# A change to a kernel

A Trainium2 kernel in raw Bass. Each change is traced through the code before it is run; then its result is given, and at the end why.

## The inputs

From the reference program:

~~~python
D_MODEL = 1024
BATCH = 1
SEQ = 256
DEPTH = 2
CHUNK = 64
N_A_LAYERS = DEPTH // 2
N_B_LAYERS = DEPTH - N_A_LAYERS
MIX_WIDTH = D_MODEL
MEM_TOKENS = 256
MEM_HEADS = 4
MEM_WIDTH = D_MODEL // 4
MEM_HEAD_DIM = MEM_WIDTH // MEM_HEADS
A_WIDTH = MIX_WIDTH - MEM_WIDTH
A_HEADS = 4
A_HEAD_DIM = A_WIDTH // A_HEADS
A_CONV = 4
B_HEAD_DIM = 64
B_HEADS = A_WIDTH // B_HEAD_DIM
B_WIDTH = B_HEADS * B_HEAD_DIM
BAND_CHUNKS = 9
BAND = BAND_CHUNKS * CHUNK
KV_PAD = BAND - CHUNK
MAX_REL = 128
REL_SIZE = MAX_REL + CHUNK
D_FF = ((8 * D_MODEL // 3 + 127) // 128) * 128
FFN_CONV = 3
A_IN = 4 * A_WIDTH + 2 * A_HEADS + MEM_WIDTH
B_IN = B_WIDTH + MEM_WIDTH
EPS = 1e-6
D_FF_2 = 2816
N_NORMS = 6
HEAD_DIM = 64
CONV_CH = 512
CONV_K = 31
SWA_HQ = 8
SWA_HKV = 2
SWA_G = SWA_HQ // SWA_HKV
WINDOW = 128
BLK = 128
FOX_H = 16
AB_IN = 2 * CONV_CH + SWA_HQ * HEAD_DIM + 2 * SWA_HKV * HEAD_DIM
AB_OUT = CONV_CH + SWA_HQ * HEAD_DIM
FOX_IN = 3 * FOX_H * HEAD_DIM + FOX_H
NEG = -1e30
def setup_inputs(seed=0):
    out = dict(first_inputs(seed))
    for name, value in second_inputs(seed + 1).items():
        if name != "x":
            out[name + "_2"] = value
    return out
def setup_inputs(seed=0):
    import zlib
    import numpy as np
    out = dict(_drawn_inputs(seed))
    spreads = {}
    factors = {'a_conv_b': 5.126, 'ffn_conv_b': 3.146, 'conv_ln_b_2': 3.628}
    for name, (base, spread) in spreads.items():
        noise = np.random.default_rng([zlib.crc32(name.encode()), seed]).standard_normal(out[name].shape)
        drawn = base * np.exp(spread * noise) if base else spread * noise
        out[name] = __import__('jax').numpy.asarray(drawn.astype(out[name].dtype))
    for name, factor in factors.items():
        out[name] = (out[name] * factor).astype(out[name].dtype)
    return out
~~~

## The kernel

This version passes the check below. Parts that the changes do not touch are left out, as marked.

~~~python
from contextlib import ExitStack
import concourse.bass as bass
from concourse import mybir
F32 = mybir.dt.float32
F32R = mybir.dt.float32r
BF16 = mybir.dt.bfloat16
ALU = mybir.AluOpType
ACT = mybir.ActivationFunctionType
AXX = mybir.AxisListType.X
P = 128
D = 1024
NCH = D // P
SEQ = 256
NTB = SEQ // P
HALF = 512
RING = 10
# ... lines 17 to 22 left out
FCH = DFF // P
A_WIDTH = 768
A_HEADS = 4
A_DH = A_WIDTH // A_HEADS
ACH = A_WIDTH // P
VA = A_DH + 1
DH = 64
# ... lines 30 to 34 left out
CONV_K = 31
# ... lines 36 to 38 left out
XW = 4 * (QUADS - 1) + SEQ
# ... lines 40 to 43 left out
CAUSAL = 3 * P
# ... lines 45 to 76 left out
ORDER = ["M0", "M1", "GQ", "VO0", "VO1", "VO2"] + [("ffn", 0)] + \
        ["VA", "VB"] + [("ffn", 1)] + [("ffn", 2)] + ["ABQ", "ABK", "GU0", "GU1"] + [("ffn", 3)] + [("ffn", 4)] + \
        ["FV0", "FVB", "FVA"] + [("ffn", 5)]
GI = {name: n for n, name in enumerate(ORDER)}
TI = {name: n for n, name in enumerate(g for g in ORDER if g not in
                                       ("VO0", "VO1", "VO2", "VA", "VB", "GU0", "GU1", "FVB", "FVA", "FV0"))}
OUT = {"a": (34, [6, 7, 0, 1, 2, 3, 4, 5], 2), "band": (128, [6, 7, 0, 1, 2, 3, 4, 5], 4),
       "swa": (282, [4, 5, 6, 7, 0, 1, 2, 3], 4), "fox": (446, [0, 1, 2, 3, 4, 5, 6, 7], 4)}
EVENTS = ["a", 0, "band", 1, 2, "swa", 3, 4, "fox", 5]
EV = {name: n for n, name in enumerate(EVENTS)}
POST = 4
FINAL = EV[1]
FREED = {}
# ... lines 90 to 123 left out
C_MIX, C_FFN, C_KV, C_FINAL, C_ACW, C_ACB, C_AHG = 0, 16, 32, 40, 48, 96, 108
C_NG2, C_LNG, C_LNB = 128, 224, 228
C_FCW = [256, 384]
C_FCB = [256 + 66, 384 + 66]
C_CW, C_CB = 512, 636
NORMS = {"a": (1, 1, 0, C_MIX), 0: (2, 2, 1, C_FFN), "kv": (3, 3, 2, C_KV), "band": (3, 4, 2, C_MIX + 8), "kv2": (3, 5, 2, C_KV),
# ... lines 130 to 155 left out
def build(nc, x, mem, norm_mix_g, norm_ffn_g, a_w_in, a_gate_b, a_conv_w, a_conv_b, a_head_g, a_w_out,
# ... lines 157 to 161 left out
    with ctx:
        def sb(name, shape, dt=F32):
            return ctx.enter_context(nc.sbuf_tensor(name, shape, dt))
        def sem(name):
            return ctx.enter_context(nc.semaphore(name))
        w_hi = sb("w_hi", [P, RING, SLOTE], F32R)
        with nc.sbuf_tensor("raw", [P, RING, SLOTE], F32) as raw:
# ... lines 169 to 172 left out
        with nc.sbuf_tensor("tk", [P, NTB, HALF], F32) as tk:
            pass
        hid_even = sb("hid_even", [P, 2, 2, SEQ], F32R)
        with nc.sbuf_tensor("stack_b", [P, 2 * HALF], F32) as stack_b:
# ... lines 177 to 179 left out
        with nc.sbuf_tensor("post_g", [P, D], F32) as post_g:
# ... lines 181 to 190 left out
        ident = sb("ident", [P, P])
# ... lines 192 to 210 left out
        emm = sb("emm", [P, NTB, A_HEADS])
        small = sb("small", [P, 2, 12])
        tap_w = sb("tap_w", [P, CCH, 4, QUADS])
        fold = sb("fold", [P, GRP])
# ... lines 215 to 220 stand in the diff
        with nc.sbuf_tensor("rowf", [P, CAUSAL], F32R) as rowf:
            pass
        misc = sb("misc", [P, 4 * CAUSAL])
        with nc.sbuf_tensor("aux", [P, B_HEADS * CAUSAL], F32) as aux:
# ... lines 225 to 232 left out
        e_sb = [aux[:, 3072:3072 + CAUSAL], aux[:, 3072 + CAUSAL:3840],
                tk[:, 0, 0:CAUSAL], tk[:, 1, 0:CAUSAL]]
# ... lines 235 to 276 left out
        conv_gate = [cv[:, 2 + b, :] for b in range(NTB)]
# ... lines 278 to 281 left out
        def act_part(part, c, b):
            return act_parts[:, part, c, b * P:(b + 1) * P]
# ... lines 284 to 306 left out
        bank = [two[j // 2][:, j % 2 * 512:(j % 2 + 1) * 512] for j in range(8)]
# ... lines 308 to 314 left out
        pj, tb, st = bank[4:6], bank[6:8], bank[3]
        num_at = [bank[6], bank[2], bank[6], bank[7]]
        def hm_turned(b, c):
            return (tb if c >= 3 else pj)[b][:, c % 3 * P:(c % 3 + 1) * P]
        place, before = {}, {}
        for phase, ways in WAYS.items():
            for n, way in enumerate(ways):
                earlier = [k for k in range(n) if ways[k] == way]
                place[PAIR0[phase] + n] = two[way]
                before[PAIR0[phase] + n] = PAIR0[phase] + earlier[-1] + 1 if earlier else 0
        landed = [sem(f"landed{r}") for r in range(RING)]
        hi_done = sem("hi_done")
        lo_done = sem("lo_done")
        w_tm = sem("w_tm")
        w_dn = sem("w_dn")
        pj_full = [sem(f"pj_full{b}") for b in range(NTB)]
        pj_free = [sem(f"pj_free{b}") for b in range(NTB)]
        t_full = [sem(f"t_full{b}") for b in range(NTB)]
        t_free = [sem(f"t_free{b}") for b in range(NTB)]
        acc_full = sem("acc_full")
        xt_full = sem("xt_full")
        ah = sem("ah")
        al = sem("al")
# ... lines 338 to 342 left out
        sq_h = sem("sq_h")
# ... lines 344 to 435 left out
        cv_std = sem("cv_std")
        cv_z = sem("cv_z")
        cv_silu = sem("cv_silu")
# ... lines 439 to 444 stand in the diff
        stored = sem("stored")
        block = ctx.enter_context(nc.Block())
        def cols(c0, c=0, n=1):
            return par[:, c0 + c:c0 + c + n]
        @block.sync
        def _(sp):
            def slot_free(t):
                if t < RING:
                    return
                kind, n = FREED[t - RING]
                sp.wait_ge({"tm": w_tm, "pj": pj_full[1], "gu": gu_full, "fp": fp_full, "dn": w_dn, "acc": acc_full}[kind], n)
# ... lines 456 to 469 left out
            def ffn(f, w_gate, g0, w_up, u0, w_down, between=None):
                gv, uv = by_rows(w_gate), by_rows(w_up)
                for i in range(4):
                    t = FFN_AT[f] + i
                    slot_free(t)
                    dst = raw[:, t % RING, 0:2 * HALF].rearrange("p (k n) -> p k n", k=2)
                    sp.dma_start(dst[:, :, 0:FW], gv[:, 2 * i:2 * i + 2, g0:g0 + FW]).then_inc(landed[t % RING], 16)
                    sp.dma_start(dst[:, :, FW:2 * FW], uv[:, 2 * i:2 * i + 2, u0:u0 + FW]).then_inc(landed[t % RING], 16)
# ... lines 478 to 493 left out
            for half in range(2):
                sp.dma_start(mem_tok[:, 0, half * HALF:(half + 1) * HALF],
                             mem[0, 0:P, half * HALF:(half + 1) * HALF]).then_inc(mem_in[half], 16)
# ... lines 497 to 525 left out
            def load_relb(h):
                sp.wait_ge(acc_full, 4 * EV["a"] + 4)
# ... lines 528 to 546 left out
            for j in range(2):
                for i in range(4):
                    t = GROUPS[f"GU{j}"][0] + i
                    slot_free(t)
                    dst = raw[:, t % RING, 0:2 * HALF].rearrange("p (k n) -> p k n", k=2)
# ... lines 552 to 571 left out
            for b in range(NTB):
                for half in range(2):
                    sp.wait_ge(x_upd, 4 * EV[5] + 2 * b + half + 1)
                    sp.dma_start(out[0, b * P:(b + 1) * P, half * HALF:(half + 1) * HALF],
                                 x_tok[:, b, half * HALF:(half + 1) * HALF]).then_inc(stored, 16)
            sp.wait_ge(stored, 16 * 4)
        @block.gpsimd
        def _(pool):
            nc.gpsimd.memset(eps[:, 0:1], EPS)
            nc.gpsimd.memset(eps[:, 1:2], 4 * EPS)
            nc.gpsimd.memset(ident[:, :], 0.0).then_inc(ident_ready, 1)
# ... lines 583 to 638 left out
            pool.wait_ge(acc_full, 4 * EV["band"] + 4)
# ... lines 640 to 680 left out
            pool.wait_ge(w_dn, FREED[OUT["swa"][0] + 1][1])
# ... lines 682 to 686 left out
        def _(act):
            split = [0]
            def splits(upto):
                while split[0] <= min(upto, SLOTS - 1):
                    t = split[0]
                    act.wait_ge(landed[t % RING], LANDED[t])
                    n = slot_size(t)
                    nc.scalar.copy(w_hi[:, t % RING, 0:n], raw[:, t % RING, 0:n]).then_inc(hi_done, 1)
                    split[0] += 1
            def fetch_table(function):
                nc.scalar.activation(fetch[:, :], eps[:, 0:1], function)
            def moment_x(ni, b):
# ... lines 699 to 706 left out
                nc.scalar.activation(ssx[:, b:b + 1], ssx[:, b:b + 1], ACT.Sqrt, bias=eps[:, 0:1], scale=1.0 / D).then_inc(std_x, 1)
            def moment_h0(e, b):
                p, scale = e - POST, (1.0 if EVENTS[e] in OUT else 4.0) / D
                bias = eps[:, 0:1] if EVENTS[e] in OUT else eps[:, 1:2]
                act.wait_ge(acc_full, 4 * e + 2 * b + 1)
# ... lines 712 to 715 left out
            def moment_h1(e, b):
                p, scale = e - POST, (1.0 if EVENTS[e] in OUT else 4.0) / D
# ... lines 718 to 734 left out
            def arrive(e, key, table, tail=True):
                first = OUT[EVENTS[e]][0] + NCH if EVENTS[e] in OUT else FFN_AT[EVENTS[e]] + 6 * STEPS
                ni = NORMS[key][2]
                fetch_table(ACT.Sqrt)
                def second_block():
                    if e >= POST:
                        moment_h1(e, 1)
                    if e == FINAL:
                        moment_x(N_FINAL, 1)
                if e >= POST:
                    moment_h0(e, 0)
                    moment_h1(e, 0)
                    moment_h0(e, 1)
                if e == FINAL:
                    moment_x(N_FINAL, 0)
                normed_hi(key, 0, second_block)
                splits(first + 3)
                moment_x(ni, 0)
                normed_hi(key, 1)
                if not tail:
                    return
                moment_x(ni, 1)
                splits(first + 5)
                if table:
                    fetch_table(table)
            def rx_ready(key, b):
                act.wait_ge(rx_done, 2 * NORMS[key][2] + b + 1)
            def whole(name, b):
                act.wait_ge(pj_full[b], GI[name] + 1)
            def ffn(f, conv):
                first = FFN_AT[f]
                def silu(b):
                    whole(("ffn", f), b)
                    rx_ready(f, b)
                    nc.scalar.activation(gate_t[b], pj[b][:, 0:FW], ACT.Silu, scale=rx[:, b:b + 1]).then_inc(ff_ga[b], 1)
# ... lines 770 to 772 left out
                def take(b):
# ... lines 774 to 776 left out
                    nc.scalar.copy(gu_t[b][:, FW:2 * FW], pj[b][:, FW:2 * FW]).then_inc(pj_free[b], 1)
# ... lines 778 to 799 left out
                for s in range(1, STEPS):
# ... lines 801 to 806 left out
                    if conv:
                        if n > 1:
                            act.wait_ge(ff_act, n - 1)
                        for k in range(2):
                            c = 2 * s + k
                            ins = nc.scalar.activation(gate_cv_all[:, k, :], gate_all[:, k, :], ACT.Identity,
                                                       bias=cols(C_FCB[f], c), scale=cols(C_FCW[f] + 2 * FCH, c))
# ... lines 814 to 825 left out
                    if s == LAST:
                        act.wait_ge(w_dn, FREED[down_slots(f, LAST - 2) + 1][1])
# ... lines 828 to 835 left out
            def turned(name, dst, b, n):
                act.wait_ge(t_full[b], TI[name] + 1)
                nc.scalar.copy(dst, tb[b][:, 0:n * P].rearrange("p (k t) -> p k t", k=n)).then_inc(t_free[b], 1)
            def exps(phase, n):
                kind, h, _ = PAIRS[phase][n]
                g = PAIR0[phase] + n
                sm = small[:, g % 2, :]
                act.wait_ge(h_max, g + 1)
                if g >= 2:
                    act.wait_ge(h_pt, g - 1)
                for half in range(2):
                    src = place[g][:, half * 512:] if kind.startswith("mem") else \
                        (s_band if kind == "band" else s_sb)[:, g % 2, half * CAUSAL:]
                    for b, (lo, hi) in enumerate(cuts(kind)):
                        c = 2 * half + b
                        ins = nc.scalar.activation(p_sb[:, g % 2, half * 512 + lo:half * 512 + hi], src[:, lo:hi], ACT.Exp,
                                                   bias=sm[:, c:c + 1], scale=DH ** -0.5, accum_out=sm[:, 4 + c:5 + c])
                if kind == "swa":
                    ins = nc.scalar.activation(sm[:, 8:12], sm[:, 8:12], ACT.Exp)
                ins.then_inc(h_exp, 1)
            def pt_copy(phase, n):
                kind, _, _ = PAIRS[phase][n]
                g, w = PAIR0[phase] + n, width(kind)
                act.wait_ge(h_pt, g + 1)
                if g >= 2:
                    act.wait_ge(h_o, g - 1)
                nc.scalar.copy(pt_sb[:, g % 2, :].rearrange("p (a n) -> p a n", a=2)[:, :, 0:w],
                               place[g][:, :].rearrange("p (a n) -> p a n", a=2)[:, :, 0:w]).then_inc(h_ptc, 1)
            def o_hi(phase, n):
                g, (kind, _, c) = PAIR0[phase] + n, PAIRS[phase][n]
                act.wait_ge(h_o, g + 1)
                nc.scalar.copy(out_whole(kind, c, 0), place[g][:, 0:SEQ]).then_inc(h_ohi, 1)
# ... lines 868 to 878 left out
            def log_sigmoid(n, k):
                act.wait_ge(gates_z, n)
                nc.scalar.activation(lf_sb[:, :, 0:k], za_sb[:, :, 0:k], ACT.Exp, scale=-1.0).then_inc(gates_e, 1)
                act.wait_ge(gates_e, 2 * n - 1)
                nc.scalar.activation(za_sb[:, :, 0:k], lf_sb[:, :, 0:k], ACT.Ln, bias=1.0).then_inc(gates_e, 1)
            act.wait_ge(ident_ready, 1)
            fetch_table(ACT.Sqrt)
            def mem_hi(b, half):
                act.wait_ge(xt_full, 2 * b + half + 1)
                nc.scalar.copy(act_parts[:, 0, 4 * half:4 * half + 4, b * P:(b + 1) * P],
                               acc[b][half].rearrange("p (k t) -> p k t", k=4)).then_inc(ah, 4)
# ... lines 890 to 911 left out
            def take_vo(j, b):
                name = f"VO{j}"
                whole(name, b)
                if j == 0:
                    nc.scalar.activation(vaug[:, b, 0:2, 0:A_DH], pj[b][:, 0:2 * A_DH].rearrange("p (h e) -> p h e", h=2), ACT.Copy,
                                         scale=rx[:, b:b + 1])
# ... lines 918 to 924 left out
                ins.then_inc(pj_free[b], 1)
            def last_tap(name):
                act.wait_ge(fp_taken, PI[name] + 1)
                for m in range(2):
                    c = a_chunk(name) + m
                    ins = nc.scalar.activation(qk[:, c, :], raw_qk[:, m, :], ACT.Identity, bias=cols(C_ACB, c),
                                               scale=cols(C_ACW + 3 * 12, c))
# ... lines 932 to 936 left out
            def exp_decay(h):
                act.wait_ge(ml_x, h + 1)
                nc.scalar.activation(e_sb[h], p_sb[:, h % 2, 0:CAUSAL], ACT.Exp).then_inc(ml_e, 1)
# ... lines 940 to 956 left out
            nc.scalar.activation(emm[:, :, :], emm[:, :, :], ACT.Exp, scale=-1.0).then_inc(gates_em, 1)
# ... lines 958 to 986 left out
            for b in range(NTB):
                act.wait_ge(pj_free[b], GI["VO1"] + 1)
            nc.scalar.activation(o_gate[:, :, 0:SEQ], o_gate[:, :, 0:SEQ], ACT.Sigmoid).then_inc(gate_open, 1)
# ... lines 990 to 993 left out
            def head_squares(stage):
# ... lines 995 to 1003 left out
                nc.scalar.activation(small[:, 1, 4 * stage:4 * stage + 4], small[:, 0, 4 * stage:4 * stage + 4], ACT.Sqrt,
                                     bias=eps[:, 0:1], scale=1.0 / A_DH).then_inc(ml_std, 1)
            def heads_hi(stage):
                for b in range(NTB):
                    act.wait_ge(ml_t, 2 * stage + b + 1)
                    for c in range(3 * stage, 3 * stage + 3):
                        nc.scalar.activation(act_part(0, c, b), hm_turned(b, c), ACT.Copy, scale=cols(C_AHG, c)).then_inc(ml_yhi, 1)
# ... lines 1011 to 1016 left out
            arrive(EV["a"], 0, ACT.Silu)
            ffn(0, True)
            arrive(EV[0], "kv", None, tail=False)
            def take_v(name, b, at, n):
                whole(name, b)
                rx_ready("kv", b)
                to_values(b, at, 0, n).then_inc(pj_free[b], 1)
            def hi_chunk(key, c, b):
                nc.scalar.activation(act_part(0, c, b), acc[b][c // 4][:, c % 4 * P:(c % 4 + 1) * P], ACT.Copy,
                                     scale=cols(NORMS[key][3], c)).then_inc(ah, 1)
            def band_hi(b):
                if b == 0:
                    whole("VA", 0)
                for c in range(NCH):
                    if b and c % 4 == 0:
                        act.wait_ge(al, 16 * NORMS["kv"][1] + 8 * b + c + 4)
                    if b and c % 2 == 0:
                        act.wait_ge(w_tm, FREED[108 + c // 2][1]) if c < 6 else whole("VA", 1)
                    hi_chunk("band", c, b)
            def keys_hi(half):
                act.wait_ge(fp_full, PI["Q2"] + 1) if half else act.wait_ge(w_tm, FREED[PART_AT["Q2"]][1])
                for b in range(NTB):
                    for c in range(4 * half, 4 * half + 4):
                        hi_chunk("kv2", c, b)
            band_hi(0)
            splits(113)
            band_hi(1)
            moment_x(NORMS["kv"][2], 1)
            take_v("VA", 0, 0, HALF)
            splits(114)
            take_v("VA", 1, 0, HALF)
            splits(119)
            exps("band", 0)
            splits(122)
            pt_copy("band", 0)
            splits(123)
            o_hi("band", 0)
# ... lines 1054 to 1057 left out
            exps("band", 1)
# ... lines 1059 to 1062 left out
            exps("band", 2)
            splits(131)
            exps("band", 3)
            splits(132)
            pt_copy("band", 2)
            exps("band", 4)
# ... lines 1069 to 1078 left out
            exps("band", 5)
            splits(136)
            exps("band", 6)
            pt_copy("band", 5)
            splits(137)
            o_hi("band", 5)
            pt_copy("band", 6)
            exps("band", 7)
            splits(139)
            o_hi("band", 6)
            pt_copy("band", 7)
            splits(140)
            o_hi("band", 7)
            splits(141)
            arrive(EV["band"], 1, ACT.Silu)
# ... lines 1094 to 1105 stand in the diff
            def take_turned_u(c):
                act.wait_ge(u_full, c)
                nc.scalar.copy(cv[:, c, :], bank[2][:, 0:SEQ]).then_inc(u_taken[c], 1)
            def take_key(b):
                to_tkq("ABK", "swa", b, P)
                to_values(b, 0, P, P).then_inc(pj_free[b], 1)
            def conv_out(c):
                act.wait_ge(cv_pe, c + 1)
                nc.scalar.activation(cv[:, c, :], bank[4 + c][:, 0:SEQ], ACT.Identity, bias=cols(C_CB, c)).then_inc(cv_pe_out, 1)
            to_tkq("ABQ", "swa", 0).then_inc(pj_free[0], 1)
            splits(275)
            to_tkq("ABQ", "swa", 1).then_inc(pj_free[1], 1)
            splits(277)
            take_key(0)
            splits(278)
            take_key(1)
            splits(279)
# ... lines 1123 to 1148 stand in the diff
            o_hi("swa", 2)
            pt_copy("swa", 3)
            splits(289)
            o_hi("swa", 3)
# ... lines 1153 to 1160 left out
            nc.scalar.activation(rstd_c, bank[5][:, 0:SEQ], ACT.Sqrt, bias=eps[:, 0:1]).then_inc(cv_std, 1)
            for c in range(CCH):
                act.wait_ge(cv_z, c + 1)
                nc.scalar.activation(sqv[:, c, :], cv[:, c, :], ACT.Silu, bias=cols(C_LNB, c),
                                     scale=cols(C_LNG, c)).then_inc(cv_silu, 1)
# ... lines 1166 to 1168 left out
            arrive(EV["swa"], 3, ACT.Silu)
            ffn(3, False)
            arrive(EV[3], 4, ACT.Silu)
            ffn(4, False)
            arrive(EV[4], "fox", ACT.Exp)
            def take_values(name, at, b, n):
# ... lines 1175 to 1183 stand in the diff
            take_values("FVA", SEQ * 2, 0, NARROW)
            splits(432)
            take_values("FVA", SEQ * 2, 1, NARROW)
            splits(435)
# ... lines 1188 to 1204 stand in the diff
            for b in range(NTB):
                moment_h0(EV[5], b)
                moment_h1(EV[5], b)
        @block.vector
        def _(dve):
# ... lines 1210 to 1215 left out
            def splits(upto):
                while split[0] <= min(upto, SLOTS - 1):
                    t = split[0]
                    dve.wait_ge(hi_done, t + 1)
                    r, n = t % RING, slot_size(t)
                    nc.vector.tensor_tensor(w_lo[:, r, 0:n], raw[:, r, 0:n], w_hi[:, r, 0:n], ALU.subtract).then_inc(lo_done, 1)
                    split[0] += 1
            def root_x(ni, b):
                dve.wait_ge(std_x, 2 * ni + b + 1)
                nc.vector.reciprocal(rx[:, b:b + 1], ssx[:, b:b + 1]).then_inc(rx_done, 1)
            def rx_ready(key, b):
                dve.wait_ge(rx_done, 2 * NORMS[key][2] + b + 1)
            def normed_lo(key, b, halves=(0, 1)):
                idx, inst, ni, col = NORMS[key]
                for half in halves:
                    dve.wait_ge(ah, 16 * inst + 8 * b + 4 * half + 4)
                    for c in range(4 * half, 4 * half + 4):
                        nc.vector.scalar_tensor_tensor(out=act_part(1, c, b), in0=x_turned(idx, b, c),
                                                       scalar=cols(col, c), in1=act_part(0, c, b), op0=ALU.mult,
                                                       op1=ALU.subtract).then_inc(al, 1)
            def rows(half):
                return slice(half * HALF, (half + 1) * HALF)
            def gained(e, b, half):
# ... lines 1239 to 1245 stand in the diff
            def added(e, b):
                p = e - POST
                dve.wait_ge(std_h, 2 * p + b + 1)
                step(nc.vector.reciprocal(rs[:, b:b + 1], msh[:, b:b + 1]))
# ... lines 1250 to 1253 left out
            def residual(e, b):
                if e < POST:
                    for half in range(2):
                        dve.wait_ge(acc_full, 4 * e + 2 * b + half + 1)
# ... lines 1258 to 1272 left out
            def arrive(e, key, tail=True):
                first = OUT[EVENTS[e]][0] + NCH if EVENTS[e] in OUT else FFN_AT[EVENTS[e]] + 6 * STEPS
                ni = NORMS[key][2]
                residual(e, 0)
                if e == FINAL:
                    final_norm(0)
                if e < POST:
                    residual(e, 1)
                else:
                    gained(e, 1, 0)
                normed_lo(key, 0, [0])
                if e == FINAL:
                    final_norm(1)
                if e >= POST:
                    gained(e, 1, 1)
                    added(e, 1)
                normed_lo(key, 0, [1])
                splits(first + 3)
                root_x(ni, 0)
                normed_lo(key, 1)
                if not tail:
                    return
                root_x(ni, 1)
                splits(first + 5)
            def ffn(f, conv):
                first = FFN_AT[f]
                def gated(b):
                    dve.wait_ge(ff_ga[b], f + 1)
                    nc.vector.tensor_tensor(hid_t[b], pj[b][:, FW:2 * FW], gate_t[b], ALU.mult).then_inc(pj_free[b], 1)
# ... lines 1302 to 1322 left out
                def halves_sum(part, f, s, dst):
                    dve.wait_ge(ff_half[part], wide(f, s))
                    nc.vector.tensor_tensor(dst, wide_half(part, 0), half_sb[part], ALU.add).then_inc(ff_sum[part], 1)
# ... lines 1326 to 1379 left out
            def scores(phase, n):
# ... lines 1381 to 1388 left out
                else:
# ... lines 1390 to 1394 left out
                    for half in range(2):
                        bias = swab[:, n % 2, half * CAUSAL:(half + 1) * CAUSAL] if kind == "swa" else causal[:, :]
# ... lines 1397 to 1412 left out
            def probs(phase, n):
                kind, _, _ = PAIRS[phase][n]
                g = PAIR0[phase] + n
                sm = small[:, g % 2, :]
                dve.wait_ge(h_exp, g + 1)
                if kind == "swa":
                    step(nc.vector.tensor_tensor(sm[:, 4:8], sm[:, 4:8], sm[:, 8:12], ALU.add))
                step(nc.vector.reciprocal(sm[:, 4:8], sm[:, 4:8]))
                for half in range(2):
                    for b, (lo, hi) in enumerate(cuts(kind)):
                        p = p_sb[:, g % 2, half * 512 + lo:half * 512 + hi]
                        ins = nc.vector.tensor_scalar(p, p, sm[:, 4 + 2 * half + b:5 + 2 * half + b], None, ALU.mult)
                ins.then_inc(h_p, 1)
# ... lines 1426 to 1440 left out
            def gate_logits(name, key, b, lo, n, bias):
                dve.wait_ge(pj_full[b], GI[name] + 1)
# ... lines 1443 to 1445 left out
            def sigmoid_start(name, k, zcol):
                for b in range(NTB):
                    dve.wait_ge(pj_free[b], GI[name] + 1)
# ... lines 1449 to 1455 left out
            def take_mem(j, b):
                dve.wait_ge(pj_full[b], GI[f"M{j}"] + 1)
                nc.vector.tensor_copy(tk[:, b, 0:SEQ], pj[b][:, 0:SEQ])
                nc.vector.tensor_copy(mv[:, j, b, :], pj[b][:, SEQ:HALF]).then_inc(pj_free[b], 1)
            def mem_lo(b, half):
                dve.wait_ge(ah, 8 * b + 4 * half + 4)
# ... lines 1462 to 1494 left out
            def take_gq(b):
                gate_logits("GQ", "a", b, 0, GATES, gate_b[:, :])
                nc.vector.tensor_scalar(tk[:, b, 0:SEQ], pj[b][:, GATES:NARROW], rx[:, b:b + 1], None, ALU.mult).then_inc(pj_free[b], 1)
# ... lines 1498 to 1568 left out
            def heads_lo(stage):
                for b in range(NTB):
                    dve.wait_ge(ml_yhi, 6 * stage + 3 * b + 3)
                    for c in range(3 * stage, 3 * stage + 3):
                        nc.vector.scalar_tensor_tensor(out=act_part(1, c, b), in0=hm_turned(b, c), scalar=cols(C_AHG, c),
                                                       in1=act_part(0, c, b), op0=ALU.mult, op1=ALU.subtract).then_inc(ml_ylo, 1)
# ... lines 1575 to 1644 left out
            for b in range(NTB):
                dve.wait_ge(pj_free[b], GI["VO2"] + 1)
# ... lines 1647 to 1652 left out
            arrive(EV["a"], 0)
            ffn(0, True)
            arrive(EV[0], "kv", tail=False)
            def lo_chunk(key, c, b):
                nc.vector.scalar_tensor_tensor(out=act_part(1, c, b), in0=acc[b][c // 4][:, c % 4 * P:(c % 4 + 1) * P],
                                               scalar=cols(NORMS[key][3], c), in1=act_part(0, c, b), op0=ALU.mult,
# ... lines 1659 to 1666 stand in the diff
                    dve.wait_ge(ah, 16 * NORMS["kv2"][1] + 8 * half + 4 * b + 4)
                    for c in range(4 * half, 4 * half + 4):
                        lo_chunk("kv2", c, b)
            def take_part(name, src, dst):
                dve.wait_ge(fp_full, PI[name] + 1)
                nc.vector.tensor_tensor(dst, src.rearrange("p (k t) -> p k t", k=2), rstd2, ALU.mult).then_inc(fp_taken, 1)
# ... lines 1673 to 1677 left out
            root_x(NORMS["kv"][2], 1)
            splits(115)
            dve.wait_ge(rstd_ps, SPREAD.index("kv") + 1)
# ... lines 1681 to 1721 left out
            probs("band", 6)
# ... lines 1723 to 1725 left out
            probs("band", 7)
# ... lines 1727 to 1730 left out
            arrive(EV["band"], 1)
            ffn(1, True)
            arrive(EV[1], 2)
            ffn(2, False)
# ... lines 1735 to 1743 stand in the diff
            def take_turned_u(c):
                dve.wait_ge(u_full, c)
                nc.vector.tensor_copy(cv[:, c, :], bank[3][:, 0:SEQ]).then_inc(u_taken[c], 1)
            splits(275)
            turned("ABQ", qk[:, 0:4, :], 0, 0, 4).then_inc(t_free[0], 1)
            splits(277)
            turned("ABQ", qk[:, 0:4, :], 1, 0, 4).then_inc(t_free[1], 1)
            splits(278)
            for b in range(NTB):
# ... lines 1753 to 1785 stand in the diff
            for c in range(CCH):
                nc.vector.tensor_tensor(cv[:, c, :], cv[:, c, :], bank[4][:, 0:SEQ], ALU.subtract).then_inc(cv_c, 1)
            dve.wait_ge(cv_std, 1)
            step(nc.vector.reciprocal(rstd_c, rstd_c))
# ... lines 1790 to 1795 left out
            arrive(EV["swa"], 3)
            ffn(3, False)
            arrive(EV[3], 4)
            ffn(4, False)
            arrive(EV[4], "fox")
            def take_fvb(b):
                gate_logits("FVB", "fox", b, NARROW - FOX_H, FOX_H, fox_b[:, :])
                nc.vector.tensor_scalar(vtok[:, b, D - NARROW + FOX_H:D], pj[b][:, 0:NARROW - FOX_H], rx[:, b:b + 1], None,
                                        ALU.mult).then_inc(pj_free[b], 1)
# ... lines 1805 to 1842 left out
            for m in range(4):
# ... lines 1844 to 1849 left out
                    o_lo("fox", 2 * m - 1)
                if m < 3:
                    take_pair(m + 1, 0)
                probs("fox", 2 * m)
# ... lines 1854 to 1865 stand in the diff
                residual(EV[5], b)
        @block.tensor
        def _(pe):
            def mm(dst, a, w, start, stop):
                return nc.tensor.matmul(dst, a, w, start=start, stop=stop, skip_group_check=True)
# ... lines 1871 to 1875 left out
            def project(name, b, between=None):
                a, ns, n = GROUPS[name]
                per = NCH // ns
                if GI[name]:
                    pe.wait_ge(pj_free[b], GI[name])
                for k in range(NCH):
                    t = a + k // per
# ... lines 1883 to 1885 left out
                    if k % per == 0:
                        slot_ready(t)
                    hi, lo = whole_slot(t, per)
                    mm(pj[b][:, 0:n], act_part(0, k, b), hi[:, k % per, :], k == 0, False)
                    mm(pj[b][:, 0:n], act_part(0, k, b), lo[:, k % per, :], False, False)
                    ins = mm(pj[b][:, 0:n], act_part(1, k, b), hi[:, k % per, :], False, k == NCH - 1)
                    if b and k % per == per - 1 and k < NCH - 1:
                        ins.then_inc(w_tm, 1)
                ins.then_inc(pj_full[b], 1)
            def first_project(name, b, key, mid=None):
                a, ns, n = GROUPS[name]
                per, inst = NCH // ns, NORMS[key][1]
                if GI[name]:
                    pe.wait_ge(pj_free[b], GI[name])
                for k in range(NCH):
                    if k % per == 0:
                        slot_ready(a + k // per)
                    hi, lo = whole_slot(a + k // per, per)
                    pe.wait_ge(ah, 16 * inst + 8 * b + k + 1)
                    mm(pj[b][:, 0:n], act_part(0, k, b), hi[:, k % per, :], k == 0, False)
                    mm(pj[b][:, 0:n], act_part(0, k, b), lo[:, k % per, :], False, False)
                if mid:
                    mid()
                for k in range(NCH):
                    hi, lo = whole_slot(a + k // per, per)
                    pe.wait_ge(al, 16 * inst + 8 * b + k + 1)
                    ins = mm(pj[b][:, 0:n], act_part(1, k, b), hi[:, k % per, :], False, k == NCH - 1)
                    if b and k % per == per - 1 and k < NCH - 1:
                        ins.then_inc(w_tm, 1)
                ins.then_inc(pj_full[b], 1)
            def turn(name, b, n, src=None):
                pe.wait_ge(pj_free[b], GI[name] + 1)
                if TI[name]:
                    pe.wait_ge(t_free[b], TI[name])
                src = tk[:, b, :] if src is None else src
                for c in range(n):
                    ins = nc.tensor.transpose(tb[b][:, c * P:(c + 1) * P], src[:, c * P:(c + 1) * P], ident[:, :])
                ins.then_inc(t_full[b], 1)
            def turn_x(key, b):
                idx = NORMS[key][0]
                for half in range(2):
                    if idx == 1:
                        pe.wait_ge(x_in[b], 16)
                    elif idx - 2 == FINAL:
# ... lines 1930 to 1932 left out
                    for c in range(4 * half, 4 * half + 4):
                        ins = nc.tensor.transpose(x_turned(idx, b, c), x_tok[:, b, c * P:(c + 1) * P], ident[:, :])
                        if c == 0 and b == 0 and ahead(idx):
                            ins.then_inc(xt_full, 1)
                    ins.then_inc(xt_full, 1)
# ... lines 1938 to 1945 stand in the diff
                slot_ready(t)
                hi, lo = whole_slot(t, 4)
                for k in range(4):
                    c = 4 * i + k
                    if normed:
                        pe.wait_ge(ah, normed(c))
                        pe.wait_ge(al, normed(c))
                    for j in range(2):
                        d, w = dst[:, j * SEQ:(j + 1) * SEQ], slice(j * P, (j + 1) * P)
                        mm(d, hi[:, k, w], act_parts[:, 0, c, :], c == 0 and j == 0, False)
                        mm(d, hi[:, k, w], act_parts[:, 1, c, :], False, False)
                        ins = mm(d, lo[:, k, w], act_parts[:, 0, c, :], False, c == NCH - 1)
                ins.then_inc(fp_full if i else w_tm, 1)
            def ffn(f, conv):
                def turn_hid(b):
                    turn(("ffn", f), b, 4 if conv else 2, gu_t[b] if conv else hid_t[b])
                def gate_or_up(s, part):
# ... lines 1963 to 1971 left out
                    else:
                        pe.wait_ge(pj_free[part], GI[("ffn", f)] + 1)
                    for i in range(2):
                        t = gate_slots(f, s) + 2 * part + i
                        slot_ready(t)
                        hi, lo = whole_slot(t, 4)
# ... lines 1978 to 1989 left out
                        ins.then_inc(gu_full if i else w_tm, 1)
                def down(s, b, halves=(0, 1)):
# ... lines 1992 to 1997 left out
                    for half in halves:
                        for k in range(2):
                            t = down_slots(f, s) + k
                            slot_ready(t)
                            hi, lo = whole_slot(t, 2)
# ... lines 2003 to 2007 left out
                            if end:
                                ins.then_inc(acc_full, 1)
# ... lines 2010 to 2033 left out
            def out_chunk(phase, ready, i, b, halves=(0, 1), last=1):
# ... lines 2035 to 2038 left out
                hi, lo = whole_slot(t, 2)
# ... lines 2040 to 2042 left out
                for half in halves:
# ... lines 2044 to 2046 left out
                    if end:
                        ins.then_inc(acc_full, 1)
# ... lines 2049 to 2070 left out
            def scores(phase, n):
# ... lines 2072 to 2075 left out
                dst = [place[g][:, half * 512:(half + 1) * 512] for half in range(2)]
# ... lines 2077 to 2127 left out
            def all_taken(name, last_turn):
                for b in range(NTB):
                    pe.wait_ge(pj_free[b], GI[name] + 1)
# ... lines 2131 to 2138 left out
            def first_slot(b, i):
                a, ns, n = GROUPS["M0"]
                per = NCH // ns
                hi, lo = whole_slot(a + i, per)
# ... lines 2143 to 2152 left out
                if i == ns - 1:
                    ins.then_inc(pj_full[b], 1)
                elif b:
                    ins.then_inc(w_tm, 1)
# ... lines 2157 to 2209 left out
            def numerator(h):
# ... lines 2211 to 2217 left out
                dst = num_at[h]
                nc.tensor.matmul(dst[:, 0:VA], pt_sb[:, h % 2, 0:P], vaug[:, 0, h, :], start=True, stop=True, skip_group_check=True)
                nc.tensor.matmul(dst[:, VA:2 * VA], pt_sb[:, h % 2, P:2 * P], vaug[:, 0, h, :], start=True, stop=False, skip_group_check=True)
                nc.tensor.matmul(dst[:, VA:2 * VA], pt_sb[:, h % 2, 2 * P:3 * P], vaug[:, 1, h, :], start=False, stop=True,
                                 skip_group_check=True).then_inc(ml_num, 1)
            def turn_heads(stage):
                for b in range(NTB):
                    if stage:
                        pe.wait_ge(ml_h, 3 + b)
                    else:
                        pe.wait_ge(pj_free[b], GI["VO2"] + 1)
# ... lines 2229 to 2258 left out
            pe.wait_ge(pj_free[0], GI["VO0"] + 1)
# ... lines 2260 to 2265 left out
            pe.wait_ge(pj_free[1], GI["VO0"] + 1)
# ... lines 2267 to 2314 left out
            def band_normed(c):
                return 16 * NORMS["band"][1] + NCH + c + 1
            def keys_normed(c):
                return 16 * NORMS["kv2"][1] + 8 * (c // 4) + 4 + c % 4 + 1
            def band_part(name, dst, i):
                if i == 0 and name in ("Q2", "K0", "K1", "K2"):
                    pe.wait_ge(fp_taken, PI[name] - 1)
                part(name, dst, i, {"QM": band_normed, "K0": keys_normed}.get(name))
            def band_ready(c, b):
                pe.wait_ge(h_olo, PAIR0["band"] + (c - 6 if c >= 6 else c + 2) + 1)
            def band_out(i, b):
                if i == 0:
                    pe.wait_ge(h_olo, PAIR0["band"] + (6 if b else 3))
                out_chunk("band", band_ready, i, b)
            turn_x("kv", 0)
            first_project("VA", 0, "kv", lambda: turn_x("kv", 1))
            first_project("VA", 1, "kv")
            band_part("QM", bank[7], 0)
            band_part("QM", bank[7], 1)
            spread_rstd("kv", bank[6])
            pe.wait_ge(pj_free[0], GI["VA"] + 1)
            band_part("Q0", bank[4], 0)
            pe.wait_ge(fp_taken, PI["QM"] + 1)
            scores("band", 0)
            band_part("Q0", bank[4], 1)
            pe.wait_ge(pj_free[1], GI["VA"] + 1)
# ... lines 2341 to 2372 left out
            for b in range(NTB):
                pe.wait_ge(pj_free[b], GI["VB"] + 1)
# ... lines 2375 to 2399 left out
            def stack(i):
                for b in range(NTB):
                    pe.wait_ge(pj_free[b], GI["GU0"] + 1)
                for g in range(2):
# ... lines 2404 to 2407 left out
                    for b in range(NTB):
                        for r in range(4):
                            lo, hi = (0, CONV_K + P - r) if b == 0 else (CONV_K + P - r, XW)
# ... lines 2411 to 2415 left out
            def turn_u(c):
                for b in range(NTB):
                    pe.wait_ge(pj_free[b], GI[f"GU{c // 2}"] + 1)
# ... lines 2419 to 2423 left out
            def conv(c, q0=0, q1=QUADS):
# ... lines 2425 to 2430 left out
                if c < 2:
                    pe.wait_ge(pj_free[c], GI["GU1"] + 1)
                else:
                    pe.wait_ge(h_olo, PAIR0["swa"] + 3)
                for q in range(q0, q1):
                    for g in range(4):
                        ins = nc.tensor.matmul(bank[4 + c][GRP * g:GRP * g + GRP, 0:SEQ], tap_cols(c, g)[:, GRP * q:GRP * q + GRP],
                                               stacked(c, g)[:, 4 * q:4 * q + SEQ], start=q == 0, stop=q == QUADS - 1,
                                               skip_group_check=True)
# ... lines 2440 to 2515 left out
            def fox_part(m, which, i):
# ... lines 2517 to 2519 left out
                if i == 0 and m == 0:
                    pe.wait_ge(pj_free[which], GI["FVA"] + 1)
# ... lines 2522 to 2599 left out
~~~

## The check

Each version is built for the chip and then run in the instruction-level simulator with its race detector on. The run must end, and the outputs must be finite and agree with the reference within bounds. A version can fail by a data race, a semaphore race, a deadlock, NaN or inf, wrong values, a read of memory that it has not written, or a refusal by the build. The simulator fills memory that was never written with NaN and refuses most reads of bytes that still belong to an earlier tile.

## Change 1, to the kernel above

~~~diff
--- before.py
+++ after.py
@@ -215,6 +215,7 @@
         shift = sb("shift", [P, CONV_K + P])
         ssx = sb("ssx", [P, NTB])
         rx = sb("rx", [P, NTB])
+        half_rx = sb("half_rx", [P, NTB])
         ssh = sb("ssh", [P, NTB, 2])
         msh = sb("msh", [P, NTB])
         rs = sb("rs", [P, NTB])
@@ -439,6 +440,8 @@
         cv_hi = sem("cv_hi")
         cv_lo = sem("cv_lo")
         swab_ready = sem("swab_ready")
+        rx_halved = sem("rx_halved")
+        cv_tanh = sem("cv_tanh")
         cv_gate = [sem(f"cv_gate{b}") for b in range(NTB)]
         cv_pe = sem("cv_pe")
         cv_pe_out = sem("cv_pe_out")
@@ -1094,12 +1097,19 @@
             ffn(1, True)
             arrive(EV[1], 2, ACT.Silu)
             ffn(2, False)
-            arrive(EV[2], "swa", ACT.Sigmoid)
+            arrive(EV[2], "swa", ACT.Exp)
+            for b in range(NTB):
+                rx_ready("swa", b)
+            nc.scalar.mul(half_rx[:, :], rx[:, :], 0.5).then_inc(rx_halved, 1)
+            act.wait_ge(rx_halved, 1)
             def take_gate(j, b):
                 whole(f"GU{j}", b)
-                rx_ready("swa", b)
-                nc.scalar.activation(conv_gate[b], pj[b][:, 0:SEQ], ACT.Sigmoid,
-                                     scale=rx[:, b:b + 1]).then_inc(cv_gate[b], 1)
+                if j:
+                    act.wait_ge(pj_free[b], GI["GU0"] + 1)
+                h = half_rx[:, b:b + 1]
+                nc.scalar.activation(conv_gate[b], pj[b][:, 0:SEQ], ACT.Tanh, scale=h).then_inc(cv_tanh, 1)
+                act.wait_ge(cv_tanh, 2 * j + b + 1)
+                nc.scalar.activation(conv_gate[b], conv_gate[b], ACT.Identity, bias=h, scale=h).then_inc(cv_gate[b], 1)
             def copy_stacked(c, i):
                 act.wait_ge(x_full, 4 * c + 2 * i + 1)
                 nc.scalar.copy(stacked(c, 2 * i), bank[2][:, 0:XW]).then_inc(x_act, 1)
@@ -1123,26 +1133,25 @@
             take_gate(0, 0)
             splits(280)
             exps("swa", 0)
+            exps("swa", 1)
             splits(281)
-            exps("swa", 1)
             take_gate(0, 1)
             pt_copy("swa", 0)
             splits(282)
             pt_copy("swa", 1)
             o_hi("swa", 0)
             copy_stacked(0, 0)
-            splits(284)
+            splits(283)
             take_gate(1, 0)
             o_hi("swa", 1)
+            exps("swa", 2)
             copy_stacked(0, 1)
             splits(285)
-            exps("swa", 2)
+            take_gate(1, 1)
+            exps("swa", 3)
+            take_turned_u(2)
+            pt_copy("swa", 2)
             splits(286)
-            exps("swa", 3)
-            take_gate(1, 1)
-            splits(287)
-            pt_copy("swa", 2)
-            take_turned_u(2)
             conv_out(0)
             splits(288)
             conv_out(1)
@@ -1175,9 +1184,8 @@
                 whole(name, b)
                 rx_ready("fox", b)
                 to_values(b, at, 0, n).then_inc(pj_free[b], 1)
+            take_values("FV0", 0, 0, HALF)
             splits(428)
-            take_values("FV0", 0, 0, HALF)
-            splits(429)
             take_values("FV0", 0, 1, HALF)
             splits(431)
             log_sigmoid(2, FOX_H)
@@ -1188,17 +1196,20 @@
             for m in range(4):
                 t = fox_slots(m, 0)
                 splits(t + 8)
+                if m == 3:
+                    o_hi("fox", 5)
                 exps("fox", 2 * m)
-                if m:
+                if m in (1, 2):
                     o_hi("fox", 2 * m - 1)
                 splits(t + 9)
                 exps("fox", 2 * m + 1)
                 pt_copy("fox", 2 * m)
-                splits(t + 10)
+                splits(t + (11 if m == 3 else 10))
                 pt_copy("fox", 2 * m + 1)
                 o_hi("fox", 2 * m)
+            splits(455)
             o_hi("fox", 7)
-            splits(459)
+            splits(457)
             arrive(EV["fox"], 5, ACT.Silu)
             ffn(5, False)
             fetch_table(ACT.Sqrt)
@@ -1239,7 +1250,7 @@
                 p = e - POST
                 if b == 0 and half == 0:
                     dve.wait_ge(gain_in, 16 * (p + 2))
-                dve.wait_ge(sq_h, 4 * p + 2 * b + half + 1)
+                dve.wait_ge(acc_full, 4 * e + 2 * b + half + 1)
                 nc.vector.scalar_tensor_tensor(out=hg[:, b, rows(half)], in0=acc[b][half],
                                                scalar=1.0 if EVENTS[e] in OUT else rx[:, b:b + 1],
                                                in1=post_g[:, rows(half)], op0=ALU.mult, op1=ALU.mult).then_inc(hg_done, 1)
@@ -1659,8 +1670,10 @@
                                                op1=ALU.subtract).then_inc(al, 1)
             def band_lo(b, halves=(0, 1)):
                 for c in [4 * half + i for half in halves for i in range(4)]:
-                    if c % 4 == 0:
-                        dve.wait_ge(ah, 16 * NORMS["band"][1] + 8 * b + c + 4)
+                    if b:
+                        dve.wait_ge(ah, 16 * NORMS["band"][1] + 8 + c + 1)
+                    elif c % 4 == 0:
+                        dve.wait_ge(ah, 16 * NORMS["band"][1] + c + 4)
                     lo_chunk("band", c, b)
             def keys_lo(half):
                 for b in range(NTB):
@@ -1735,9 +1748,8 @@
             arrive(EV[2], "swa")
             def take_u(j, b):
                 dve.wait_ge(cv_gate[b], j + 1)
-                nc.vector.scalar_tensor_tensor(out=tk[:, b, j * SEQ:(j + 1) * SEQ], in0=pj[b][:, SEQ:HALF], scalar=rx[:, b:b + 1],
-                                               in1=conv_gate[b], op0=ALU.mult,
-                                               op1=ALU.mult).then_inc(pj_free[b], 1)
+                nc.vector.tensor_tensor(tk[:, b, j * SEQ:(j + 1) * SEQ], pj[b][:, SEQ:HALF], conv_gate[b],
+                                        ALU.mult).then_inc(pj_free[b], 1)
             def copy_stacked(c, i):
                 dve.wait_ge(x_full, 4 * c + 2 * i + 2)
                 nc.vector.tensor_copy(stacked(c, 2 * i + 1), bank[3][:, 0:XW]).then_inc(x_dve, 1)
@@ -1753,33 +1765,30 @@
                 turned("ABK", qk[:, 4:5, :], b, 0, 1).then_inc(t_free[b], 1)
             splits(279)
             take_u(0, 0)
-            splits(280)
             scores("swa", 0)
             scores("swa", 1)
+            probs("swa", 0)
+            splits(280)
+            probs("swa", 1)
             splits(281)
-            probs("swa", 0)
             take_u(0, 1)
-            probs("swa", 1)
             splits(282)
             take_turned_u(1)
             o_lo("swa", 0)
             copy_stacked(0, 0)
-            splits(284)
-            take_u(1, 0)
             scores("swa", 2)
             o_lo("swa", 1)
+            take_u(1, 0)
             copy_stacked(0, 1)
-            splits(285)
+            splits(284)
             scores("swa", 3)
             probs("swa", 2)
-            splits(286)
+            splits(285)
             take_u(1, 1)
+            take_turned_u(3)
             probs("swa", 3)
-            splits(287)
-            take_turned_u(3)
             splits(288)
             o_lo("swa", 2)
-            splits(289)
             o_lo("swa", 3)
             splits(291)
             dve.wait_ge(cv_mu, 1)
@@ -1854,12 +1863,13 @@
                 scores("fox", 2 * m + 1)
                 splits(t + 9)
                 probs("fox", 2 * m + 1)
-                splits(t + 10)
+                splits(t + (11 if m == 3 else 10))
                 if m < 3:
                     take_pair(m + 1, 1)
             o_lo("fox", 6)
+            splits(454)
             o_lo("fox", 7)
-            splits(459)
+            splits(457)
             arrive(EV["fox"], 5)
             ffn(5, False)
             for b in range(NTB):
@@ -1938,8 +1948,7 @@
             def spread_rstd(key, dst):
                 for b in range(NTB):
                     pe.wait_ge(rx_done, 2 * NORMS[key][2] + b + 1)
-                    ins = nc.tensor.matmul(dst[:, b * P:(b + 1) * P], rx[:, b:b + 1].to_broadcast([P, P]), ident[:, :],
-                                           start=True, stop=True, skip_group_check=True)
+                    ins = nc.tensor.transpose(dst[:, b * P:(b + 1) * P], rx[:, b:b + 1].to_broadcast([P, P]), ident[:, :])
                 ins.then_inc(rstd_ps, 1)
             def part(name, dst, i, normed=None):
                 t = PART_AT[name] + i
~~~

### Trace

1. Hunks in diff order.
- New SBUF `half_rx` [128, 2] F32; new semaphores `rx_halved`, `cv_tanh`.
- ACT: `arrive(EV[2], "swa", ACT.Exp)`; `take_gate` becomes Tanh then Identity on `conv_gate[b]` = `cv[:, 2 + b, :]`, reading `pj[b]`.
- ACT swa order: `exps`, `splits`, `take_gate`, `take_turned_u(2)` moved.
- ACT fox: `take_values("FV0", ...)` before `splits(428)`; `o_hi("fox", 5)` moved; 459 becomes 457.
- DVE `gained`: wait on `sq_h` becomes a wait on `acc_full`; reads `acc[b][half]`, writes `hg`.
- DVE `band_lo`: for b = 1 waits chunk by chunk on `ah`; reads `acc[1][c // 4]`.
- DVE `take_u`: `scalar_tensor_tensor` becomes `tensor_tensor`.
- DVE swa and fox order: splits and takes moved.
- PE `spread_rstd`: matmul becomes transpose.

2. `half_rx`. Is it written before it is read? ACT runs `rx_ready("swa", b)` for b = 0 and 1, then `nc.scalar.mul(half_rx[:, :], rx[:, :], 0.5).then_inc(rx_halved, 1)`, then waits `rx_halved` >= 1. Both columns of `rx` are complete for that norm, and the same-engine read is fenced. `half_rx` itself is 8 bytes per partition. Closed by `act.wait_ge(rx_halved, 1)`.

3. `take_gate` arithmetic and counts. tanh(rx·z/2)·(rx/2) + rx/2 equals rx·sigmoid(rx·z), so dropping the `rx` scalar in `take_u` leaves the product unchanged. `cv_tanh` values: calls run (0,0), (0,1), (1,0), (1,1), waiting for 1, 2, 3, 4; one engine increments and the order matches. The Identity reads what Tanh wrote only after that wait. For j = 1 the old gate in `conv_gate[b]` must be consumed: `act.wait_ge(pj_free[b], GI["GU0"] + 1)` is met by `take_u(0, b)`. The Trainium skill lists tanh in the exp set, so the table order also agrees. `take_u` has one PSUM input and one SBUF input, which is legal.

4. Is `conv_gate[0]` overwritten by the earlier `take_turned_u(2)`, which writes `cv[:, 2, :]`? ACT waits `u_full` >= 2, and PE's `turn_u` waits `pj_free[b] >= GI["GU1"] + 1` for c // 2 = 1, hence after `take_u(1, b)`. The same holds for `take_turned_u(3)` and `conv_gate[1]`. Closed for the overwrite.

5. swa order, deadlock. DVE now runs `take_u(0,0)`, `scores` 0 and 1, `probs(0)`, `splits(280)`, `probs(1)`, `splits(281)`, `take_u(0,1)`. ACT runs `splits(280)`, `exps` 0 and 1, `splits(281)`, `take_gate(0,1)`. `splits(280)` on DVE wants `hi_done` 281, given before ACT's `exps`. Next, DVE `scores("swa", 2)` precedes `take_u(1,0)`; ACT does `take_gate(1,0)`, `o_hi(1)`, then `exps(2)`. Whether PE issues scores 2 before anything needing GU1 freed is in left-out lines. No cycle appears in what is printed. `take_gate(1,1)` follows `splits(285)` on both engines.

6. fox order. `OUT["fox"]` starts at 446 and has 8 slots, so FFN slots start at 454; `arrive` itself runs `splits(first + 3)` = 457. Reducing 459 to 457 leaves 458 and 459 to `splits(first + 5)`. `o_hi("fox", 5)` waits `h_o`, which needs `pt_copy` 5 from m = 2, already issued. It closes on the printed lines; PE's fox order is left out.

7. `spread_rstd`. The old product is sum over k of rx[k]·I[k,n] = rx[n]. The transpose of a tensor whose columns all equal rx gives rx[n] in every row. The values agree; fp32 output matches the input dtype.

8. `band_lo(1)`. The old lines waited at c = 0 for `ah` offset 8 + 4 and at c = 4 for 8 + 8: ACT had finished all four chunks of `acc[1][c // 4]`, one 512-column bank. Now at c = 0 the wait is base + 8 + 1. ACT's `hi_chunk("band", 1, 1)` reads columns 128:256 of `acc[1][0]` while DVE's `lo_chunk("band", 0, 1)` reads columns 0:128 of the same bank, all partitions. Does anything hold ACT back? For b = 1 it waits `al` for the `kv` instance only at c = 0 and 4, and at c = 2 `w_tm`, which is PE's. At c = 1 there is no wait at all, so ACT issues chunk 1 right behind chunk 0 while DVE wakes on chunk 0's `ah`. The data is ordered (`act_part(0, c, 1)` is written before its increment), but the bank is not. The Trainium skill's PSUM page says any two different engines on one bank and quadrant collide, ScalarE read with VectorE read included, disjoint columns included. The middle trip c = 5 (bank `acc[1][1]`, ACT on chunk 6) repeats this; at c = 7 ACT has no chunk left in the bank.

9. `gained`. The old wait `sq_h >= 4 * p + 2 * b + half + 1` put DVE after ACT's moment of that half. The new wait is `acc_full >= 4 * e + 2 * b + half + 1`. ACT's `moment_h0` waits exactly `acc_full >= 4 * e + 2 * b + 1`. For e = POST = 4, b = 0, half = 0 both wait for 17, and PE's one increment releases both. The body of `moment_h0` is left out, but its name, its wait and the semaphore `sq_h` show it consuming that half of `acc`. DVE then reads `acc[0][0]` as `in0` with no order against it. `gain_in` orders only a DMA. The later `std_h` wait sits in `added`, after the read. If the square's discarded output lay in `hg`, a write race would add to this; that line is unseen.

10. Could a shared-bank read by ACT and DVE be normal in this kernel? Printed pairs all order them: `normed_lo` waits for four chunks, `heads_lo` waits for three per bank, `keys_lo` for four, `take_u` waits `cv_gate`, and turned copies use banks 2 and 3 apart. So both edits remove separations that the rest of the code keeps.

11. Weighing. The gate rewrite, the transpose and the reorderings close on their printed waits, apart from PE orders that are left out. The two loosened waits leave ACT and DVE unordered on one PSUM bank. `band_lo(1)` comes first in program time, in the band phase, and `gained` follows from event 4. The forecast is a race report for a PSUM bank conflict; the doubt is whether the detector counts two reads.

Verdict before the run: it fails with a data race (chance of passing: 33 in 100).

### Result

The version failed with a data race.

~~~text
PsumBankConflict: PSUM bank conflict (core 0): DVE READ(two1) and the earlier Activation READ(two1) both use PSUM bank 2, partitions 0-31, and nothing orders them: the earlier instruction is Activation instruction #339 and engine DVE is only synchronized with Activation instructions through #338.
Prior Instruction I-1907 : ACT Activation out=[dt.float32r@act_parts_set+384:[[4096, 128], [1, 128]]] in=[dt.float32@two1_set+128:[[1024, 128], [1, 128]], 0, dt.float32@par_set+9:[[640, 128], [1, 1]], 0] func=ActivationFunctionType.Copy  update:S[ah]++1
Current Instruction I-4877 : DVE TensorScalarPtr wait:S[ah]>=73 out=[dt.float32r@act_parts_set+2176:[[4096, 128], [1, 128]]] in=[dt.float32@two1_set:[[1024, 128], [1, 128]], dt.float32@par_set+8:[[640, 128], [1, 1]], dt.float32r@act_parts_set+128:[[4096, 128], [1, 128]]] op0=AluOpType.mult reverse0=False op1=AluOpType.subtract reverse1=False apply_transpose=False is_tensor_scalar_addr=False is_scalar_tensor_tensor=True is_tensor_tensor_scan=False negate_second_output=False  update:S[al]++1
~~~

## Trying a fix

Step 8 found it: `ah` >= 73 is 64 + 8 + 0 + 1 in `band_lo(1)`. I-4877 is `lo_chunk` 0, I-1907 `hi_chunk` 1, both reading PSUM bank 2, `two1`. A repair must await whole banks; step 9's `gained` needs `sq_h` likewise.

~~~diff
--- before.py
+++ after.py
@@ -1251,5 +1251,5 @@
                 if b == 0 and half == 0:
                     dve.wait_ge(gain_in, 16 * (p + 2))
-                dve.wait_ge(acc_full, 4 * e + 2 * b + half + 1)
+                dve.wait_ge(sq_h, 4 * p + 2 * b + half + 1)
                 nc.vector.scalar_tensor_tensor(out=hg[:, b, rows(half)], in0=acc[b][half],
                                                scalar=1.0 if EVENTS[e] in OUT else rx[:, b:b + 1],
@@ -1671,8 +1671,6 @@
             def band_lo(b, halves=(0, 1)):
                 for c in [4 * half + i for half in halves for i in range(4)]:
-                    if b:
-                        dve.wait_ge(ah, 16 * NORMS["band"][1] + 8 + c + 1)
-                    elif c % 4 == 0:
-                        dve.wait_ge(ah, 16 * NORMS["band"][1] + c + 4)
+                    if c % 4 == 0:
+                        dve.wait_ge(ah, 16 * NORMS["band"][1] + 8 * b + c + 4)
                     lo_chunk("band", c, b)
             def keys_lo(half):
~~~

For b = 1 the waits become 76 and 80, so ACT has read all four chunks of a bank before DVE starts on it. The `sq_h` wait likely puts each `gained` read after ACT's square. Both waits stood in the passing version, so neither should add a deadlock. The gate, the transpose and the reorderings remain; the left-out PE order in the swa and fox phases could still hide a second fault. Chance of passing: 82 in 100.

The patched version passed the check.

The run confirms that the restored waits remove the reported conflict, and it shows no deadlock; the patched version was not run on a chip. The patch cures the fault but gives up the chunk-by-chunk start of `band_lo(1)` and the early start of `gained`. "step 9's `gained` needs `sq_h` likewise" is too firm: it guesses at the left-out body of `moment_h0`, and no run tested that hunk alone. "A repair must await whole banks" is too strict: ACT could instead wait, before each next chunk of a bank, until DVE has read the chunk before it, which would also order the two engines on the bank; no run tried that.

## Why change 1 failed

The deciding rule comes from the message and from the Trainium skill's PSUM page: two engines on one bank and quadrant at once collide, a ScalarE read with a VectorE read included, disjoint columns included. The bytes are not shared, but the bank is. Before the change, a wait for four finished chunks, one whole bank, protected these lines. By that page, an overlap on a chip raises `PSUM_COLLISION` and mostly gives wrong read data, so a chip is at risk too (not run).

The trace in hindsight. Step 8 decided it. One false statement: step 5, "`take_gate(1,1)` follows `splits(285)` on both engines"; DVE runs `take_u(1, 1)` there, and `take_gate(1, 1)` runs on ACT alone. Step 8's list of ACT's waits is short: for `b` = 1 `band_hi` also waits `w_tm` at c = 0 and 4 and `pj_full[1]` at c = 6, all raised by PE, so its conclusion stands. Step 11's doubt is settled: the checker counts two reads. Step 9's second fault was not reached, as the failing run stopped first. Its ACT read sits in left-out lines and is likely; the patched version restores `sq_h`, so its pass does not show whether the fault was there. Steps 5 and 6 leaned on PE orders that are left out; the patched version keeps those reorderings and passed.

To carry over. When a cross-engine wait on PSUM reads is split from a whole bank to single chunks, check whether the producing engine still reads that bank for its next chunk; reads by two engines in disjoint columns of one bank and quadrant still need an order.
